# A change to a kernel

A Trainium2 kernel in Tile for eight cores. Each change is traced through the code before it is run; then its result is given, and at the end why.

## The inputs

From the reference program:

~~~python
D_MODEL = 1024
BATCH = 1
SEQ = 512
DEPTH = 1
RWKV_HEAD_DIM = 64
RWKV_HEADS = D_MODEL // (2 * RWKV_HEAD_DIM)
RWKV_WIDTH = RWKV_HEADS * RWKV_HEAD_DIM
DECAY_LORA = 64
ICLR_LORA = 64
GATE_LORA = 128
GN_EPS = 64e-5
N_DIR = 2
DA_HEAD_DIM = 64
DA_HEADS = D_MODEL // (4 * DA_HEAD_DIM)
DA_V_DIM = 2 * DA_HEAD_DIM
DA_QK_WIDTH = DA_HEADS * 2 * DA_HEAD_DIM
DA_V_WIDTH = DA_HEADS * DA_V_DIM
SUBLN_EPS = 1e-5
Q_BLOCK = 128
ROPE_THETA = 500000.0
ROPE_DIM = DA_HEAD_DIM // 4
D_FF = 4 * D_MODEL
PLE_DIM = 256
N_BRANCH = 2
RMS_EPS = 1e-6
RWKV_COLS = 3 * RWKV_WIDTH + N_DIR * DECAY_LORA + N_DIR * ICLR_LORA + GATE_LORA
DA_COLS = 2 * DA_QK_WIDTH + DA_V_WIDTH
GATE_COLS = N_BRANCH * D_MODEL
IN_COLS = RWKV_COLS + DA_COLS + GATE_COLS
kernel_name = "hybrid_rwkv7_diffattn_gated_encoder"
~~~

The reference program's inputs, by name, type and shape, before any split over the cores:

~~~text
x: bfloat16 [1, 512, 1024]
p: bfloat16 [1, 1, 512, 256]
norm_mix: bfloat16 [1, 1024]
w_in: bfloat16 [1, 1024, 5504]
shift_mu_prev: bfloat16 [1, 1920]
shift_mu_next: bfloat16 [1, 1920]
rwkv_w0: bfloat16 [1, 2, 512]
rwkv_w2: bfloat16 [1, 2, 64, 512]
rwkv_a0: bfloat16 [1, 2, 512]
rwkv_a2: bfloat16 [1, 2, 64, 512]
rwkv_g2: bfloat16 [1, 128, 512]
rwkv_k_k: bfloat16 [1, 512]
rwkv_k_a: bfloat16 [1, 512]
rwkv_r_k: bfloat16 [1, 8, 64]
rwkv_ln_w: bfloat16 [1, 512]
rwkv_ln_b: bfloat16 [1, 512]
rwkv_w_o: bfloat16 [1, 512, 1024]
da_lq1: bfloat16 [1, 64]
da_lk1: bfloat16 [1, 64]
da_lq2: bfloat16 [1, 64]
da_lk2: bfloat16 [1, 64]
da_subln_w: bfloat16 [1, 128]
da_w_o: bfloat16 [1, 512, 1024]
w_out: bfloat16 [1, 1024, 1024]
norm_ffn: bfloat16 [1, 1024]
w_ff1: bfloat16 [1, 1024, 4096]
w_ff2: bfloat16 [1, 4096, 1024]
norm_ple: bfloat16 [1, 1024]
w_ple_gate: bfloat16 [1, 1024, 1024]
w_ple_proj: bfloat16 [1, 256, 1024]
norm_final: bfloat16 [1024]
~~~

## The kernel

This version passes the check below. Parts that the changes do not touch are left out, as marked.

~~~python
import math
import numpy as np
import ml_dtypes
from concourse import mybir
import concourse.bass as bass
ALU = mybir.AluOpType
AF = mybir.ActivationFunctionType
BF = mybir.dt.bfloat16
F32 = mybir.dt.float32
ALL = ("core_a", "core_b", "hbm")
G8 = [list(range(8))]
def input_shard_spec():
    return {
        "x": (None, ALL, None),
        "p": (None, None, ALL, None),
        "rwkv_w0": (None, None, ALL),
        "rwkv_w2": (None, None, None, ALL),
        "rwkv_a0": (None, None, ALL),
        "rwkv_a2": (None, None, None, ALL),
        "rwkv_g2": (None, None, ALL),
        "rwkv_k_k": (None, ALL),
        "rwkv_k_a": (None, ALL),
# ... lines 23 to 28 left out
def _consts():
# ... lines 30 to 34 left out
    S, T = s[:, None], t[None, :]
    D = d[:, None]
    strict = np.where(D == 0, S < T, S > T).astype(np.float32)
    incl = np.where(D == 0, S <= T, S >= T).astype(np.float32)
    m4 = np.concatenate([strict, incl, strict, incl], axis=1)
    lv, lvt = [], []
    for l in (1, 2, 4, 8, 16, 32):
        same = (S // (2 * l)) == (T // (2 * l))
        lo = same & ((S // l) % 2 == 1) & ((T // l) % 2 == 0)
        hi = same & ((S // l) % 2 == 0) & ((T // l) % 2 == 1)
# ... lines 45 to 76 left out
def kernel(tc, ins, outs):
    nc = tc.nc
    PE, V, A, P, SP = nc.tensor, nc.vector, nc.scalar, nc.gpsimd, nc.sync
# ... lines 80 to 83 left out
    scanm_d = nc.inline_tensor(scanm_np)
    CE = math.exp(-0.5)
    with tc.sbuf_pool(name="sb", bufs=1) as sb, tc.psum_pool(name="ps", bufs=1) as pp:
        GROUPS = {
            "s0": ("loA", "hA"), "s1": ("hT", "f2_0"), "s2": ("w_gtb", "w_ff"), "s6": ("w_rw", "w_pg"), "s7": ("w_out", "fin"),
            "b0": ("thw", "lnv", "x1"), "b1": ("lw", "x2"), "b2": ("I_", "x3"), "b4": ("junk", "oo"),
            "d0": ("twd", "x1g"), "d1": ("tha", "n1_sq"), "d2": ("na", "x2g"), "d3": ("kf", "n2_sq"), "d4": ("sqk", "sq3"),
            "d5": ("dgk", "x3g"), "d6": ("kT", "mg"), "d7": ("warm", "mb"), "d8": ("prk", "dq"), "d10": ("e3", "yo"),
            "d11": ("sgd", "rv"), "f0": ("AM", "f1"), "f1": ("PTs", "fR0"), "t1": ("t1", "lno"), "t2": ("t2", "oR"),
            "zu": ("xn", "ZU"), "g0": ("ZR", "f2_1"), "g1": ("ZV", "f2_2"),
        }
        TAGS = {n: g for g, ns in GROUPS.items() for n in ns}
        ROT = {"Xr": 4, "Tmr": 4, "Umr": 4, "pe": 2, "u": 2, "dm": 2}
        def T(name, shape, dt=BF, rot=None):
            if rot:
                return sb.tile(shape, dt, name=name, tag=rot, bufs=ROT[rot])
            return sb.tile(shape, dt, name=name, tag=TAGS.get(name, name))
        def PS(tag, shape=(128, 512), dt=F32):
            return pp.tile(list(shape), dt, name="ps_" + tag, tag=tag, bufs={"r": 5, "o": 3}[tag])
        def nosync(after, before):
            tc.add_manual_dep(after.ins, before.ins.name,
                              mybir.DependencyInfo(mybir.DependencyClass.NoSync, mybir.DependencyReason.DATA), reason="order")
        tanhs = []
        def ld(dst, src, eng=SP):
            return eng.dma_start(out=dst, in_=src)
        def after(later, first):
            tc.add_manual_dep(later.ins, first.ins.name,
                              mybir.DependencyInfo(mybir.DependencyClass.Sync, mybir.DependencyReason.DATA), reason="queue")
            return later
        ET = mybir.EngineType
        with tc.manual_schedule(engines={ET.PE, ET.DVE, ET.Activation, ET.SP}):
            warm = T("warm", [128, 512])
            V.memset(warm[:], 0.0)
            psw = PS("o")
            for i in range(9):
                PE.matmul(psw[:], warm[:, 0:128], warm[:], start=True, stop=True)
            cst = T("cst", [128, big.shape[1]])
            pa = T("pa", [15, 128])
# ... lines 122 to 152 left out
            C = {k: cst[:, o:o + n] for k, (o, n) in offs.items()}
# ... lines 154 to 161 left out
            V.memset(ones[:], 1.0)
            m64 = T("m64", [64, 64])
            V.memset(m64[:], 1.0 / 64)
            m1024 = T("m1024", [128, 128])
            V.memset(m1024[:], 1.0 / 1024)
            m128 = T("m128", [128, 128])
            V.memset(m128[:], 1.0 / 128)
            scanm = T("scanm", [128, 512])
            V.memset(scanm[:], 1.0)
            V.memset(scanm[:, 0::64], 0.0)
            E1 = T("E1", [128, 8, 65])
            V.memset(E1[:, :, 0:1], 1.0)
            V.memset(E1[:, :, 64:65], 1.0)
            Pst = T("Pst", [128, 8, 64])
            V.memset(Pst[0:64, 0, :], 0.0)
            V.memset(Pst[64:128, 7, :], 0.0)
            def pad(name, M=128):
                u = T(name, [128, 514], rot="u")
                V.memset(u[0:M, 0:1], 0.0)
                V.memset(u[0:M, 513:514], 0.0)
                return u
            u_k, u_rv = pad("u_k", 64), pad("u_rv")
            ss = T("ss", [64, 1], F32)
            rs = T("rs", [64, 1], F32)
            junk = T("junk", [64, 1024])
            A.activation(junk[:], x_own[:], AF.Square, accum_out=ss[:])
            V.tensor_scalar(ss[:], ss[:], 1.0 / 1024, 1e-6, op0=ALU.mult, op1=ALU.add)
            P.tensor_tensor(rs[:], ss[:], nhalf[0:64, 0:1], op=ALU.pow)
            ps = PS("o", (128, 8), BF)
            PE.transpose(ps[:], pa[0:8, :], ident[0:8, 0:8])
            gmix = T("gmix", [128, 8], F32)
            V.tensor_copy(gmix[:], ps[:])
            epsc = T("epsc", [128, 4], F32)
            V.memset(epsc[:, 0:1], 64e-5)
            V.memset(epsc[:, 1:2], 1e-6)
            V.memset(epsc[:, 2:3], 1e-5)
            xn = T("xn", [64, 1024])
            V.tensor_scalar(xn[:], x_own[:], rs[:], None, op0=ALU.mult)
# ... lines 200 to 231 left out
            def wload(name, cols, k=8, src=None):
                t = T(name, [128, k, cols])
                ld(t[:], src)
                return t
# ... lines 236 to 269 left out
            MUP = {"wd": 8, "ad": 9, "gd": 10, "r": 40, "k": 41, "v": 42}
            MUN = {"wd": 11, "ad": 12, "gd": 13, "r": 43, "k": 44, "v": 45}
            KK, KA, LNW, LNB, RK, SUB, GF, GP, GO = 50, 51, 52, 53, 54, 14, 0, 8, 16
# ... lines 273 to 285 left out
            def cols(nm, sl):
                return (c0[sl, C0[nm]:C0[nm] + 1], pc[sl, MUP[nm]:MUP[nm] + 1], pc[sl, MUN[nm]:MUN[nm] + 1])
            def diag3(nm, base=None):
                out = []
                for j, col in enumerate(cols(nm, slice(0, 128))):
                    t = T(f"dg_{nm}{j}", [128, 128])
                    V.tensor_scalar(t[:], (ident if base is None else base[:]), col, None, op0=ALU.mult)
                    out.append(t[:])
                return out
            def diag_dup(nm):
                out = []
                for j, col in enumerate(cols(nm, slice(0, 64))):
                    t = T(f"dg_{nm}{j}", [64, 128])
                    V.tensor_scalar(t[:].rearrange("p (a b) -> p a b", a=2),
                                    ident[0:64, 0:64].unsqueeze(1).to_broadcast([64, 2, 64]), col, None, op0=ALU.mult)
                    out.append(t[:])
                return out
# ... lines 303 to 319 left out
            def proj_mm(ps, w, ks, M=128):
                for k in ks:
                    PE.matmul(ps[0:M, :].rearrange("p (r t) -> p r t", r=8), w[:, k, :], hTv[:, :, k, :],
                              start=(k == 0), stop=(k == 7))
            def shift(u, mats, rows, ps):
                for j, o in enumerate((1, 0, 2)):
                    PE.matmul(ps, mats[j], u[rows, o:o + 512], start=(j == 0), stop=(j == 2))
            def shift_lo(j, mats, tag="r"):
                ps = PS(tag)
                pv = ps[:].rearrange("p (r t) -> p r t", r=8)
                PE.matmul(pv, mats[0], loV[:, :, j, :], start=True, stop=False)
                PE.matmul(pv[:, :, 1:64], mats[1], loV[:, :, j, 0:63], start=False, stop=False)
                PE.matmul(pv[:, 1:8, 0:1], mats[1], loV[:, 0:7, j, 63:64], start=False, stop=False)
                PE.matmul(pv[:, :, 0:63], mats[2], loV[:, :, j, 1:64], start=False, stop=False)
                PE.matmul(pv[:, 0:7, 63:64], mats[2], loV[:, 1:8, j, 0:1], start=False, stop=True)
                return ps
            def ch(t):
                return t[:].rearrange("p (n c) -> p n c", n=8)
# ... lines 338 to 367 left out
            I_ = T("I_", [128, 512], F32)
# ... lines 369 to 378 left out
            WC = T("WC", [128, 8], F32)
            A.activation(WC[:], I_[:, 63::64], AF.Exp)
            dgk = T("dgk", [128, 4, 128])
            for t4 in range(4):
                V.tensor_scalar(dgk[:, t4, :], ident, rk4[:, t4:t4 + 1], None, op0=ALU.mult)
            ps_q = PS("o")
            proj_mm(ps_q, w_qk, range(0, 3))
            ps_b = PS("r")
            PE.matmul(ps_b[:], ones[:], dgk[:].rearrange("p a b -> p (a b)"), start=True, stop=True)
            proj_mm(ps_q, w_qk, range(3, 7))
            ZR = T("ZR", [128, 8, 2, 64])
            nbt = T("nbt", [128, 512])
            kkn = T("kkn", [128, 512])
            V.tensor_tensor(nbt[:], na[:], e3[:], op=ALU.mult)
            V.scalar_tensor_tensor(kkn[:], kT[:], pc[:, KK:KK + 1], ps_b[:], op0=ALU.mult, op1=ALU.mult)
            V.tensor_tensor(nbt[:], kkn[:], nbt[:], op=ALU.mult)
            hv = [slice(0, 64), slice(64, 128)]
            iv = [E1[0:64, :, 1:65], E1[64:128, :, 0:64]]
# ... lines 397 to 401 left out
            qk = T("qk", [128, 512])
            sgd = T("sgd", [128, 512])
            def quads(h):
                for j in range(4):
                    for lo_, hi in ((0, 64), (64, 128)):
                        yield j, h * 4 + j, lo_, hi, slice(j * 64, j * 64 + 64)
            def each():
                for n in range(8):
                    for d in range(2):
                        yield n, d * 64, d * 64 + 64
            def c4(ap):
                return ap.rearrange("p (n c) -> p n c", n=4)
            def bc(c, n=8):
                return c.unsqueeze(1).to_broadcast([128, n, 64])
            eye = C["eye2"]
            strict, incl = C["m4"][:, 0:64], C["m4"][:, 64:128]
            AB = T("AB", [128, 8, 64])
            Tm = T("Tm", [128, 8, 64])
            Um = T("Um", [128, 8, 64])
            pAB = []
            for h in range(2):
                pA = PS("r", (128, 256))
                for j, n, lo_, hi, cs in quads(h):
                    PE.matmul(pA[lo_:hi, cs], nbt[lo_:hi, n * 64:n * 64 + 64], ZR[lo_:hi, n, 0, :], start=True, stop=True)
                pB = PS("r", (128, 256))
                for j, n, lo_, hi, cs in quads(h):
                    PE.matmul(pB[lo_:hi, cs], ZR[lo_:hi, n, 0, :], nbt[lo_:hi, n * 64:n * 64 + 64], start=True, stop=True)
                pAB.append((pA, pB))
            def seed(h):
                hs = slice(h * 4, h * 4 + 4)
                pA, pB = pAB[h]
                V.tensor_tensor(AB[:, hs], c4(pA[:]), bc(strict, 4), op=ALU.mult)
                V.tensor_tensor(Tm[:, hs], c4(pB[:]), bc(C["ml"][:, 0:64], 4), op=ALU.mult)
                V.tensor_tensor(Tm[:, hs], Tm[:, hs], bc(eye, 4), op=ALU.add)
                V.transpose(Um[:, hs].rearrange("p n c -> p (n c)"), Tm[:, hs].rearrange("p n c -> p (n c)"))
            seed(0)
            kf = T("kf", [128, 512])
            kd = T("kd", [128, 512])
            kt = T("kt", [128, 512])
            prk = T("prk", [128, 512])
            nosync(P.tensor_scalar(kf[:], tha[:], hp[:, 2:3], hp[:, 3:4], op0=ALU.mult, op1=ALU.add), rk_pow)
            P.tensor_tensor(kd[:], kT[:], kf[:], op=ALU.mult)
            P.tensor_tensor(kt[:], kd[:], e3[:], op=ALU.mult)
            t1 = T("t1", [128, 512])
            t2 = T("t2", [128, 512])
            qr = T("qr", [64, 512])
            kr = T("kr", [64, 512])
            vd = T("vd_t", [128, 4, 128])
            vdT = T("vdT", [128, 512])
            AM = T("AM", [128, 8, 3, 64])
            ZV = T("ZV", [128, 8, 2, 64])
            Vt = T("Vt", [128, 8, 64])
            NBt = T("NBt", [128, 8, 64])
            KTt = T("KTt", [128, 8, 64])
            PTs = T("PTs", [128, 4, 512])
            gT = T("gT", [64, 512])
            bon = T("bon", [64, 512])
            gnA = T("gnA", [64, 512])
            gnB = T("gnB", [64, 512])
            S = {}
            def flat(t):
                return t[:].rearrange("p n c -> p (n c)")
            def f_v():
                ps_v = PS("r")
                shift(u_rv, dg["v"], slice(64, 128), ps_v[0:64, :])
                A.copy(vT[:], ps_v[0:64, :])
            def f_r():
                ps_r = PS("r")
                shift(u_rv, dg["r"], slice(0, 64), ps_r[:])
                A.copy(rT[:], ps_r[:])
                for h in hv:
                    P.tensor_tensor(ZR[h, :, 1, :], ch(rT)[h], iv[hv.index(h)], op=ALU.mult)
                P.tensor_tensor(prk[:], rT[:], kd[:], op=ALU.mult)
            def f_q():
                proj_mm(ps_q, w_qk, range(7, 8))
                A.copy(qk[:], ps_q[:])
            def f_rope():
                ps = PS("o")
                PE.matmul(ps[:], C["rotT"], qk[:], start=True, stop=True)
                V.tensor_tensor(t2[:], ps[:], C["sinT"], op=ALU.mult)
                P.tensor_tensor(t1[:], qk[:], C["cosT"], op=ALU.mult)
                P.tensor_tensor(qr[:], t1[0:64, :], t2[0:64, :], op=ALU.add)
                P.tensor_tensor(kr[:], t1[64:128, :], t2[64:128, :], op=ALU.add)
            def f_dv(ks):
                def f():
                    if ks[0] == 0:
                        S["dv"] = PS("o")
                    proj_mm(S["dv"], w_dv, ks)
                    if ks[-1] == 7:
                        A.copy(vdT[:], S["dv"][:])
                return f
            def f_dvt():
                ps = PS("o", (128, 512), BF)
                for tt in range(4):
                    PE.transpose(ps[:, tt * 128:tt * 128 + 128], vdT[:, tt * 128:tt * 128 + 128], ident)
                A.copy(vd[:].rearrange("p a b -> p (a b)"), ps[:])
            def f_am(i, src, idx, mask):
                def f():
                    ps = PS("r")
                    for n, lo_, hi in each():
                        PE.matmul(ps[lo_:hi, n * 64:n * 64 + 64], src[lo_:hi, n * 64:n * 64 + 64], ZR[lo_:hi, n, idx, :],
                                  start=True, stop=True)
                    V.tensor_tensor(AM[:, :, i, :], ch(ps), bc(mask), op=ALU.mult)
                return f
            def f_vt():
                ps = PS("r")
                for n, lo_, hi in each():
                    PE.matmul(ps[lo_:hi, n * 64:n * 64 + 64], vT[:, n * 64:n * 64 + 64], cen[:], start=True, stop=True)
                A.copy(flat(Vt), ps[:])
            def f_tr(dst, src):
                def f():
                    ps = PS("r", (128, 512), BF)
                    for n, lo_, hi in each():
                        PE.transpose(ps[lo_:hi, n * 64:n * 64 + 64], src(n, lo_, hi), ident[lo_:hi, lo_:hi])
                    A.copy(dst, ch(ps))
                return f
            def f_akv():
                ps = PS("r")
                for n, lo_, hi in each():
                    PE.matmul(ps[lo_:hi, n * 64:n * 64 + 64], AM[lo_:hi, n, 1, :], Vt[lo_:hi, n, :], start=True, stop=True)
                A.copy(ZV[:, :, 1, :], ch(ps))
            def f_gd():
                ps = shift_lo(2, dg["gd"], "o")
                A.activation(sgd[:], ps[:], AF.Tanh, scale=0.5)
                P.tensor_scalar(sgd[:], sgd[:], 0.5, 0.5, op0=ALU.mult, op1=ALU.add)
            def f_g2():
                ps = PS("o")
                PE.matmul(ps[0:64, :], g2[:], sgd[:], start=True, stop=True)
                A.copy(gT[:], ps[0:64, :])
                P.tensor_scalar(gnA[:], gT[:], pc[0:64, LNW:LNW + 1], None, op0=ALU.mult)
            def f_bon():
                ps = PS("o")
                PE.matmul(ps[0:64, :], rkw[:], prk[:], start=True, stop=True)
                V.tensor_tensor(bon[:], ps[0:64, :], vT[:], op=ALU.mult)
                V.scalar_tensor_tensor(gnB[:], bon[:], pc[0:64, LNB:LNB + 1], gT[:], op0=ALU.add, op1=ALU.mult)
            def f_sc(qt):
                def f():
                    S["s", qt] = PS("o")
                    PE.matmul(S["s", qt][:], qr[:, qt * 128:qt * 128 + 128], kr[:], start=True, stop=True)
                return f
            def f_mx(qt):
                def f():
                    mx = T(f"mx{qt}", [128, 1], F32)
                    V.reduce_max(mx[:], S["s", qt][:], axis=mybir.AxisListType.X)
                    V.tensor_scalar(mx[:], mx[:], -0.125, None, op0=ALU.mult)
                    pe = S["p", qt] = T(f"pe{qt}", [128, 512], rot="pe")
                    sm = S["m", qt] = T(f"sm{qt}", [128, 1], F32)
                    A.activation(pe[:], S["s", qt][:], AF.Exp, scale=0.125, bias=mx[:], accum_out=sm[:])
                return f
            def f_nm(qt):
                def f():
                    sm = S["m", qt]
                    dm = S["d", qt] = T(f"dm{qt}", [128, 128], rot="dm")
                    P.tensor_tensor(sm[:], sm[:], neg1[:], op=ALU.pow)
                    P.tensor_scalar(dm[:], ident, sm[:], None, op0=ALU.mult)
                return f
            def f_tp(qt):
                def f():
                    ps = PS("o")
                    for kt_ in range(4):
                        PE.matmul(ps[:, kt_ * 128:kt_ * 128 + 128], S["p", qt][:, kt_ * 128:kt_ * 128 + 128], S["d", qt][:],
                                  start=True, stop=True)
                    A.copy(PTs[:, :, qt * 128:qt * 128 + 128], ps[:].rearrange("p (a b) -> p a b", a=4))
                return f
            gates = T("gates", [128, 16, 64])
            GS = {}
            def f_gate(w, hf, i0, i1):
                def f():
                    if i0 == 0:
                        GS[hf] = PS("o")
                    ps = GS[hf]
                    for i in range(i0, i1):
                        m, k = i // 8, i % 8
                        PE.matmul(ps[:, m * 64:m * 64 + 64], w[:, k, m * 128:m * 128 + 128], hO[:, k, :], start=(k == 0), stop=(k == 7))
                    if i1 == 64 and hf:
                        f_gt(hf)
                return f
            def f_gt(hf):
                A.activation(gates[:, hf * 8:hf * 8 + 8].rearrange("p m t -> p (m t)"), GS[hf][:], AF.Tanh, scale=0.5)
            pph = T("pph", [128, 512])
            def f_pph():
                ps = PS("o", (128, 128), BF)
                for k in range(2):
                    PE.transpose(ps[:, k * 64:k * 64 + 64], p_own[:, k * 128:k * 128 + 128], ident[0:64, 0:64])
                pT = T("pT", [128, 128])
                A.copy(pT[:], ps[:])
                ps = PS("o")
                for m in range(8):
                    for k in range(2):
                        PE.matmul(ps[:, m * 64:m * 64 + 64], w_pp[:, k, m * 128:m * 128 + 128], pT[:, k * 64:k * 64 + 64],
                                  start=(k == 0), stop=(k == 1))
                A.activation(pph[:], ps[:], AF.Copy, scale=0.5)
            ls = T("ls", [128, 4], F32)
            lt = T("lt", [128, 2, 64], F32)
            def f_lam():
                P.tensor_tensor(lt[:], lam4[:, 0::2, :], lam4[:, 1::2, :], op=ALU.mult)
                V.reduce_sum(ls[:, 0:2], lt[:], axis=mybir.AxisListType.X)
                A.activation(ls[:, 0:2], ls[:, 0:2], AF.Exp)
                P.tensor_tensor(ls[:, 2:3], ls[:, 1:2], ls[:, 0:1], op=ALU.subtract)
                P.tensor_scalar(ls[:, 3:4], ls[:, 2:3], -0.2, None, op0=ALU.add)
            def gb(i0, i1):
                return f_gate(w_gtb, 1, i0, i1)
            def ga(i0, i1):
                return f_gate(w_gta, 0, i0, i1)
            fills = [
                [f_v, lambda: seed(1)],
                [f_tr(ZV[:, :, 0, :], lambda n, a, b: ZR[a:b, n, 0, :]), f_r],
                [f_vt, f_q],
                [f_am(1, kt, 0, strict), gb(0, 8)],
                [f_rope, gb(8, 20)],
                [f_akv, gb(20, 30)],
                [f_tr(NBt[:], lambda n, a, b: nbt[a:b, n * 64:n * 64 + 64]), gb(30, 40)],
                [f_tr(KTt[:], lambda n, a, b: kt[a:b, n * 64:n * 64 + 64]), gb(40, 50)],
                [f_sc(0), gb(50, 64)],
                [f_gd],
            ]
            Th, Uh = [Tm[:, 0:4, :], Tm[:, 4:8, :]], [Um[:, 0:4, :], Um[:, 4:8, :]]
            def pflat(ap):
                return ap.rearrange("p n c -> p (n c)")
            for li in range(1, 6):
                for h in range(2):
                    Tc = Th[h]
                    X = T(f"X{li}_{h}", [128, 4, 64], rot="Xr")
# ... lines 625 to 627 left out
                    if li > 1:
                        Uc = T(f"Um{li}_{h}", [128, 4, 64], rot="Umr")
                        V.transpose(pflat(Uc[:]), pflat(Tc))
                        Uh[h] = Uc[:]
                    Uc = Uh[h]
                    V.tensor_tensor(X[:], c4(ps[:]), bc(C["ml"][:, li * 64:li * 64 + 64], 4), op=ALU.mult)
                    for f in fills[(li - 1) * 2 + h]:
                        f()
                    src, lhs = (Tc, Uc) if li < 5 else (Uc, X)
                    psn = PS("r", (128, 256))
                    PE.matmul(psn[:], ident, pflat(src), start=True, stop=False)
                    for j, n, lo_, hi, cs in quads(h):
                        rhs = X[lo_:hi, j, :] if li < 5 else Uc[lo_:hi, j, :]
                        PE.matmul(psn[lo_:hi, cs], lhs[lo_:hi, j, :], rhs, start=False, stop=(j == 3))
                    Tn = T(f"Tm{li}_{h}", [128, 4, 64], rot="Tmr")
                    A.copy(Tn[:], c4(psn[:]))
                    if li < 5:
                        Th[h] = Tn[:]
                    else:
                        Uh[h] = Tn[:]
            f_am(0, nbt, 1, incl)()
            ZU = T("ZU", [128, 8, 2, 64])
            for q in range(2):
                ps = PS("r")
                for j in range(4):
                    n = q * 4 + j
                    for lo_, hi in ((0, 64), (64, 128)):
                        PE.matmul(ps[lo_:hi, j * 128:j * 128 + 128], Uh[q][lo_:hi, j, :],
                                  ZV[lo_:hi, n].rearrange("p a b -> p (a b)"), start=True, stop=True)
                if q:
                    A.copy(ZU[:, q * 4:q * 4 + 4].rearrange("p n a b -> p (n a b)"), ps[:])
                else:
                    V.tensor_copy(ZU[:, q * 4:q * 4 + 4].rearrange("p n a b -> p (n a b)"), ps[:])
            f_dv(range(0, 3))()
            f_mx(0)()
            f_nm(0)()
            psg = PS("r")
            for n, lo_, hi in each():
                PE.matmul(psg[lo_:hi, n * 64:n * 64 + 64], ZU[lo_:hi, n, 0, :], NBt[lo_:hi, n, :], start=True, stop=True)
            GT = T("GT", [128, 8, 64])
            V.tensor_tensor(GT[:], ch(psg), bc(eye), op=ALU.add)
            psh = PS("r")
            for n, lo_, hi in each():
                i = (7 - n) if lo_ else n
                if i < 7:
                    PE.matmul(psh[lo_:hi, i * 64:i * 64 + 64], NBt[lo_:hi, n, :], ZU[lo_:hi, n, 1, :], start=True, stop=False)
                    PE.matmul(psh[lo_:hi, i * 64:i * 64 + 64], KTt[lo_:hi, n, :], Vt[lo_:hi, n, :], start=False, stop=True)
            H = T("H", [128, 7, 64])
            A.copy(H[:].rearrange("p n c -> p (n c)"), psh[:, 0:448])
            QT = T("QT", [128, 8, 64])
            def f_qt():
                psq = PS("r")
                for n, lo_, hi in each():
                    PE.matmul(psq[lo_:hi, n * 64:n * 64 + 64], ZU[lo_:hi, n, 0, :], AM[lo_:hi, n, 0, :], start=True, stop=True)
                V.tensor_tensor(QT[:], ch(psq), ZR[:, :, 1, :], op=ALU.add)
            oT = T("oT", [128, 512])
            def f_pv():
                ps_o = PS("o")
                for kt_ in range(4):
                    PE.matmul(ps_o[:], vd[:, kt_, :], PTs[:, kt_, :], start=(kt_ == 0), stop=(kt_ == 3))
                A.copy(oT[:], ps_o[:])
            def f_pc2():
                ps = PS("o", (128, 24), BF)
                PE.transpose(ps[:], pa2[:], ident[0:24, 0:24])
                V.tensor_copy(pc2[:], ps[:])
            pc2 = T("pc2", [128, 24], F32)
            ones32 = T("ones32", [64, 128], F32)
            w_ff = T("w_ff", [128, 8192])
            w_f1 = w_ff[:, 0:4096].rearrange("p (k f) -> p k f", k=8)
            w_f2 = w_ff[:, 4096:8192].rearrange("p (k f) -> p k f", k=4)
            ld(w_f1, ins["w_ff1"][0].rearrange("(k p) f -> p k f", p=128))
            V.memset(ones32[:], 1.0)
            steps = [
                [f_sc(1), f_dv(range(3, 5))],
                [f_mx(1), f_nm(1), f_dv(range(5, 8)), f_tp(0)],
                [f_sc(2), f_dvt, f_g2],
                [f_mx(2), f_nm(2), f_sc(3), f_tp(1)],
                [f_mx(3), f_nm(3), f_qt],
                [f_tp(2), f_am(2, kt, 1, incl)],
                [f_tp(3)],
            ]
            Pse = T("Pse", [128, 7, 64])
            for i in range(7):
                if i == 0:
                    ph = H[:, 0, :]
                else:
                    psh = PS("r", (128, 64))
                    for lo_, hi, n in ((0, 64, i), (64, 128, 7 - i)):
                        PE.matmul(psh[lo_:hi, :], ident[lo_:hi, lo_:hi], H[lo_:hi, i, :], start=True, stop=False)
                        PE.matmul(psh[lo_:hi, :], GT[lo_:hi, n, :], Pse[lo_:hi, i, :], start=False, stop=True)
                    ph = psh[:]
                if i < 6:
                    V.tensor_scalar(Pse[:, i + 1, :], ph, WC[:, i:i + 1], None, op0=ALU.mult)
                    P.tensor_copy(Pst[0:64, i + 1, :], Pse[0:64, i + 1, :])
                    P.tensor_copy(Pst[64:128, 6 - i, :], Pse[64:128, i + 1, :])
                else:
                    V.tensor_scalar(Pst[0:64, 7, :], ph[0:64], WC[0:64, i:i + 1], None, op0=ALU.mult)
                    V.tensor_scalar(Pst[64:128, 0, :], ph[64:128], WC[64:128, i:i + 1], None, op0=ALU.mult)
                for f in steps[i]:
                    f()
            psy = PS("r")
            for n in (1, 2, 3, 4, 5, 6, 0, 7):
                o = psy[0:64, n * 64:n * 64 + 64]
                PE.matmul(o, ZU[:, n, 1, :], AM[:, n, 0, :], start=True, stop=False)
                PE.matmul(o, Vt[:, n, :], AM[:, n, 2, :], start=False, stop=False)
                PE.matmul(o, Pst[:, n, :], QT[:, n, :], start=False, stop=True)
            dq = T("dq", [64, 512])
            A.activation(dq[:], psy[0:64, :], AF.Square)
            f_pv()
            f_bon()
            f_pc2()
            f_lam()
            A.preload_act_table_set("natural_log_exp_and_others")
            def a2a(name, src, shape):
                t = T(name, shape)
                with tc.collective(replica_groups=G8, shared_outs=[t[:]], sems=1) as cc:
                    (r,) = cc.sems
                    inc = cc.remote_dma_broadcast_einops(t[:], src, remote_sem=r, rearrange="R p S f -> S p R f")
                    cc.wait_inc(r, inc, acquire=[t[:]])
                return t
            oR = a2a("oR", oT[:].rearrange("p (s f) -> p s f", s=8), [128, 8, 64])
            ps = PS("r")
            PE.matmul(ps[0:64, :], m64[:], dq[:], start=True, stop=True)
            lnv = T("lnv", [64, 512], F32)
            A.activation(lnv[:], ps[0:64, :], AF.Ln, bias=epsc[0:64, 0:1])
            rv = T("rv", [64, 512])
            A.activation(rv[:], lnv[:], AF.Exp, scale=-0.5)
            yo = T("yo", [64, 512])
            for i in range(0, 64, 32):
                ga(i, i + 32)()
            od = T("od", [128, 4, 64])
            V.scalar_tensor_tensor(od[:], oR[:, 1::2, :], ls[:, 3:4], oR[:, 0::2, :], op0=ALU.mult, op1=ALU.add)
            oq = T("oq", [128, 256])
            odf = od[:].rearrange("p a b -> p (a b)")
            V.tensor_tensor(oq[:], odf, odf, op=ALU.mult)
            V.tensor_tensor(yo[:], psy[0:64, :], rv[:], op=ALU.mult)
            V.tensor_tensor(yo[:], yo[:], gnA[:], op=ALU.mult)
            yo_ev = V.tensor_tensor(yo[:], yo[:], gnB[:], op=ALU.add)
            yR = a2a("yR", yo[:].rearrange("p (s f) -> p s f", s=8), [64, 8, 64])
            after(ld(w_f2, ins["w_ff2"][0].rearrange("(k p) f -> p k f", p=128)), yo_ev)
            ps = PS("o")
            PE.matmul(ps[:, 0:256], m128[:], oq[:], start=True, stop=True)
            lno = T("lno", [128, 256], F32)
            A.activation(lno[:], ps[:, 0:256], AF.Ln, bias=epsc[:, 2:3])
            A.activation(lno[:], lno[:], AF.Exp, scale=-0.5)
            A.preload_act_table_set("exp_and_others")
            f_gt(0)
            on = T("on", [128, 4, 64])
            V.scalar_tensor_tensor(on[:].rearrange("p a b -> p (a b)"), odf, hp[:, 4:5], lno[:], op0=ALU.mult, op1=ALU.mult)
            ps = PS("o")
            for m in range(8):
                for k in range(4):
                    PE.matmul(ps[:, m * 64:m * 64 + 64], w_do[:, k, m * 128:m * 128 + 128], on[:, k, :], start=(k == 0), stop=(k == 3))
            mb = T("mb", [128, 512])
            V.scalar_tensor_tensor(mb[:], gates[:, 8:16].rearrange("p m t -> p (m t)"), 1.0, ps[:], op0=ALU.add, op1=ALU.mult)
            yP = T("yP", [128, 4, 64])
            V.tensor_copy(yP[0:64], yR[:, 0::2, :])
            A.copy(yP[64:128], yR[:, 1::2, :])
            ps = PS("r")
            for m in range(8):
                for k in range(4):
                    PE.matmul(ps[:, m * 64:m * 64 + 64], w_ro[:, k, m * 128:m * 128 + 128], yP[:, k, :], start=(k == 0), stop=(k == 3))
            mg = T("mg", [128, 512])
            V.scalar_tensor_tensor(mg[:], gates[:, 0:8].rearrange("p m t -> p (m t)"), 1.0, ps[:], op0=ALU.add, op1=ALU.mult)
            V.tensor_tensor(mg[:], mg[:], mb[:], op=ALU.add)
        def small_mm(w, rhs):
            ps = PS("r")
            for m in range(8):
                for k in range(8):
                    PE.matmul(ps[:, m * 64:m * 64 + 64], w[:, k, m * 128:m * 128 + 128], rhs[:, k * 64:k * 64 + 64],
                              start=(k == 0), stop=(k == 7))
            return ps
        def meansq(name, xf):
            sq = T(name + "_sq", [128, 512])
            A.activation(sq[:], xf[:], AF.Square)
            ps = PS("o", (128, 64))
            for k in range(8):
                PE.matmul(ps[:], m1024[:], sq[:, k * 64:k * 64 + 64], start=(k == 0), stop=(k == 7))
            return ps
        def gcol(c):
            return pc2[:, c:c + 8].unsqueeze(2).to_broadcast([128, 8, 64])
        def bt(t):
            return t[:].unsqueeze(1).to_broadcast([128, 8, 64])
        x1 = T("x1", [128, 512], F32)
        x1g = T("x1g", [128, 512])
        hA = T("hA", [128, 2, 8, 256])
        with tc.collective(replica_groups=G8, shared_outs=[hA[:]], sems=2) as cc:
            incs = []
            for hf in range(2):
                ps = PS("r", (128, 256))
                hs = slice(hf * 256, hf * 256 + 256)
                for m in range(4):
                    c = (hf * 4 + m) * 128
                    for k in range(8):
                        PE.matmul(ps[:, m * 64:m * 64 + 64], w_out[:, k, c:c + 128], mg[:, k * 64:k * 64 + 64],
                                  start=(k == 0), stop=(k == 7))
                V.scalar_tensor_tensor(x1[:, hs], ps[:], 0.5, xT[:, hs], op0=ALU.mult, op1=ALU.add)
                x1g_ev = V.tensor_tensor(x1g[:, hs].rearrange("p (m t) -> p m t", m=4), x1[:, hs].rearrange("p (m t) -> p m t", m=4),
                                gcol(GF)[:, hf * 4:hf * 4 + 4, :], op=ALU.mult)
                incs.append(cc.remote_dma_broadcast_einops(hA[:, hf], x1g[:, hs], remote_sem=cc.sems[hf], repeat="R p f -> S p R f"))
            for hf in range(2):
                cc.wait_inc(cc.sems[hf], incs[hf], acquire=[hA[:, hf]])
        f_pph()
        w_pg = T("w_pg", [128, 8, 1024])
        after(ld(w_pg[:], ins["w_ple_gate"][0].rearrange("(k p) f -> p k f", p=128)), x1g_ev)
        ps = meansq("n1", x1)
        r2 = T("r2", [128, 64], F32)
        V.tensor_scalar(r2[:], ps[:], 1e-6, None, op0=ALU.add)
        V.reciprocal(r2[:], r2[:])
        hAv = hA[:].rearrange("p h r (k t) -> p h r k t", k=4)
        f1 = T("f1", [128, 4, 512])
        pf = [PS("r") for m in range(4)]
        for hf in range(2):
# ... lines 841 to 844 left out
        for m in range(4):
            A.activation(f1[:, m, :], pf[m][:], AF.Relu)
            V.tensor_tensor(f1[:, m, :], f1[:, m, :], f1[:, m, :], op=ALU.mult)
        PCS = [(0, 4), (4, 6), (6, 8)]
        fR = [T(f"fR{i}", [128, 8, (b - a) * 64]) for i, (a, b) in enumerate(PCS)]
        f2 = [T(f"f2_{i}", [128, 8, b - a, 64]) for i, (a, b) in enumerate(PCS)]
        with tc.collective(replica_groups=G8, shared_outs=[t[:] for t in fR], sems=3) as cc:
            incs = []
            for i, (a, b) in enumerate(PCS):
                for m in range(a, b):
                    ps = PS("o" if m % 2 else "r")
                    for k in range(4):
                        f_mm = PE.matmul(ps[:], w_f2[:, k, m * 128:m * 128 + 128], f1[:, k, :], start=(k == 0), stop=(k == 3))
                    if m % 2:
                        A.copy(f2[i][:, :, m - a, :], ch(ps))
                    else:
                        V.tensor_copy(f2[i][:, :, m - a, :], ch(ps))
                incs.append(cc.remote_dma_broadcast_einops(fR[i][:], f2[i][:].rearrange("p s m t -> p s (m t)"),
                                                           remote_sem=cc.sems[i], rearrange="R p S f -> S p R f"))
            for i in range(3):
                cc.wait_inc(cc.sems[i], incs[i], acquire=[fR[i][:]])
        x2g = T("x2g", [128, 512])
        x2 = T("x2", [128, 512], F32)
        x2p = T("x2p", [128, 512], F32)
        sq2 = T("n2_sq", [128, 512])
        ps2 = PS("o", (64, 4))
        pg = [PS("r", (128, 256)) for _ in range(2)]
        def v4(ap):
            return ap.rearrange("p (m t) -> p m t", m=4)
        for i, (a, b) in enumerate(PCS):
# ... lines 875 to 877 left out
            for r in range(8):
                mm = PE.matmul(ps[:], ident, fR[i][:, r, :], start=(r == 0), stop=(r == 7))
                if r == 0:
                    nosync(mm, f_mm)
            def vm(ap):
                return ap.rearrange("p (m t) -> p m t", t=64)
            V.tensor_tensor(vm(x2[:, hs]), vm(ps[:]), r2[:].unsqueeze(1).to_broadcast([128, b - a, 64]), op=ALU.mult)
            V.tensor_tensor(x2[:, hs], x2[:, hs], x1[:, hs], op=ALU.add)
            A.activation(sq2[:, hs], x2[:, hs], AF.Square)
            V.tensor_tensor(vm(x2g[:, hs]), vm(x2[:, hs]), gcol(GP)[:, a:b, :], op=ALU.mult)
            P.tensor_tensor(x2p[:, hs], x2[:, hs], pph[:, hs], op=ALU.add)
            for mh in range(2):
                for m in range(4):
                    for k in range(a, b):
                        c = (mh * 4 + m) * 128
                        PE.matmul(pg[mh][:, m * 64:m * 64 + 64], w_pg[:, k, c:c + 128], x2g[:, k * 64:k * 64 + 64],
                                  start=(k == 0 and m == 0), stop=(k == 7 and m == 3))
                if mh == 0:
# ... lines 896 to 902 left out
        ps = PS("o", (128, 64))
# ... lines 904 to 908 left out
        sq3 = T("sq3", [128, 512])
        x3g = T("x3g", [128, 512])
# ... lines 911 to 940 left out
~~~

## The check

Each version is built for the chip and then run in the instruction-level simulator with its race detector on. The run must end, and the outputs must be finite and agree with the reference within bounds. A version can fail by a data race, a semaphore race, a deadlock, NaN or inf, wrong values, a read of memory that it has not written, or a refusal by the build. The simulator fills memory that was never written with NaN and refuses most reads of bytes that still belong to an earlier tile. Tile gives a tile its slot at its first write; tiles of one tag take their slots in the order in which the code first writes them, while other ready work may be reordered; a deadlock over slots is found when the kernel is built.

## Change 1, to the kernel above

~~~diff
--- before.py
+++ after.py
@@ -87,13 +87,13 @@
         GROUPS = {
             "s0": ("loA", "hA"), "s1": ("hT", "f2_0"), "s2": ("w_gtb", "w_ff"), "s6": ("w_rw", "w_pg"), "s7": ("w_out", "fin"),
             "b0": ("thw", "lnv", "x1"), "b1": ("lw", "x2"), "b2": ("I_", "x3"), "b4": ("junk", "oo"),
-            "d0": ("twd", "x1g"), "d1": ("tha", "n1_sq"), "d2": ("na", "x2g"), "d3": ("kf", "n2_sq"), "d4": ("sqk", "sq3"),
-            "d5": ("dgk", "x3g"), "d6": ("kT", "mg"), "d7": ("warm", "mb"), "d8": ("prk", "dq"), "d10": ("e3", "yo"),
-            "d11": ("sgd", "rv"), "f0": ("AM", "f1"), "f1": ("PTs", "fR0"), "t1": ("t1", "lno"), "t2": ("t2", "oR"),
+            "d0": ("twd", "dq", "x1g"), "d1": ("tha", "n1_sq"), "d2": ("na", "x2g"), "d3": ("kf", "n2_sq"), "d4": ("sqk", "rv", "sq3"),
+            "d5": ("dgk", "x3g"), "d6": ("kT", "mg"), "d7": ("warm", "mb"), "d8": ("prk",), "d10": ("e3", "yo"),
+            "d11": ("sgd",), "f0": ("AM", "f1"), "f1": ("PTs", "fR0"), "t1": ("t1", "lno"), "t2": ("t2", "oR"),
             "zu": ("xn", "ZU"), "g0": ("ZR", "f2_1"), "g1": ("ZV", "f2_2"),
         }
         TAGS = {n: g for g, ns in GROUPS.items() for n in ns}
-        ROT = {"Xr": 4, "Tmr": 4, "Umr": 4, "pe": 2, "u": 2, "dm": 2}
+        ROT = {"Xr": 4, "Tmr": 4, "Umr": 4, "pe": 4, "u": 2, "dm": 4}
         def T(name, shape, dt=BF, rot=None):
             if rot:
                 return sb.tile(shape, dt, name=name, tag=rot, bufs=ROT[rot])
@@ -172,9 +172,6 @@
             E1 = T("E1", [128, 8, 65])
             V.memset(E1[:, :, 0:1], 1.0)
             V.memset(E1[:, :, 64:65], 1.0)
-            Pst = T("Pst", [128, 8, 64])
-            V.memset(Pst[0:64, 0, :], 0.0)
-            V.memset(Pst[64:128, 7, :], 0.0)
             def pad(name, M=128):
                 u = T(name, [128, 514], rot="u")
                 V.memset(u[0:M, 0:1], 0.0)
@@ -441,7 +438,7 @@
             prk = T("prk", [128, 512])
             nosync(P.tensor_scalar(kf[:], tha[:], hp[:, 2:3], hp[:, 3:4], op0=ALU.mult, op1=ALU.add), rk_pow)
             P.tensor_tensor(kd[:], kT[:], kf[:], op=ALU.mult)
-            P.tensor_tensor(kt[:], kd[:], e3[:], op=ALU.mult)
+            kt_op = P.tensor_tensor(kt[:], kd[:], e3[:], op=ALU.mult)
             t1 = T("t1", [128, 512])
             t2 = T("t2", [128, 512])
             qr = T("qr", [64, 512])
@@ -456,8 +453,6 @@
             PTs = T("PTs", [128, 4, 512])
             gT = T("gT", [64, 512])
             bon = T("bon", [64, 512])
-            gnA = T("gnA", [64, 512])
-            gnB = T("gnB", [64, 512])
             S = {}
             def flat(t):
                 return t[:].rearrange("p n c -> p (n c)")
@@ -528,12 +523,10 @@
                 ps = PS("o")
                 PE.matmul(ps[0:64, :], g2[:], sgd[:], start=True, stop=True)
                 A.copy(gT[:], ps[0:64, :])
-                P.tensor_scalar(gnA[:], gT[:], pc[0:64, LNW:LNW + 1], None, op0=ALU.mult)
             def f_bon():
                 ps = PS("o")
                 PE.matmul(ps[0:64, :], rkw[:], prk[:], start=True, stop=True)
                 V.tensor_tensor(bon[:], ps[0:64, :], vT[:], op=ALU.mult)
-                V.scalar_tensor_tensor(gnB[:], bon[:], pc[0:64, LNB:LNB + 1], gT[:], op0=ALU.add, op1=ALU.mult)
             def f_sc(qt):
                 def f():
                     S["s", qt] = PS("o")
@@ -541,12 +534,15 @@
                 return f
             def f_mx(qt):
                 def f():
-                    mx = T(f"mx{qt}", [128, 1], F32)
+                    mx = S["x", qt] = T(f"mx{qt}", [128, 1], F32)
                     V.reduce_max(mx[:], S["s", qt][:], axis=mybir.AxisListType.X)
                     V.tensor_scalar(mx[:], mx[:], -0.125, None, op0=ALU.mult)
+                return f
+            def f_ex(qt):
+                def f():
                     pe = S["p", qt] = T(f"pe{qt}", [128, 512], rot="pe")
                     sm = S["m", qt] = T(f"sm{qt}", [128, 1], F32)
-                    A.activation(pe[:], S["s", qt][:], AF.Exp, scale=0.125, bias=mx[:], accum_out=sm[:])
+                    A.activation(pe[:], S["s", qt][:], AF.Exp, scale=0.125, bias=S["x", qt][:], accum_out=sm[:])
                 return f
             def f_nm(qt):
                 def f():
@@ -594,7 +590,7 @@
             ls = T("ls", [128, 4], F32)
             lt = T("lt", [128, 2, 64], F32)
             def f_lam():
-                P.tensor_tensor(lt[:], lam4[:, 0::2, :], lam4[:, 1::2, :], op=ALU.mult)
+                nosync(P.tensor_tensor(lt[:], lam4[:, 0::2, :], lam4[:, 1::2, :], op=ALU.mult), kt_op)
                 V.reduce_sum(ls[:, 0:2], lt[:], axis=mybir.AxisListType.X)
                 A.activation(ls[:, 0:2], ls[:, 0:2], AF.Exp)
                 P.tensor_tensor(ls[:, 2:3], ls[:, 1:2], ls[:, 0:1], op=ALU.subtract)
@@ -610,10 +606,10 @@
                 [f_am(1, kt, 0, strict), gb(0, 8)],
                 [f_rope, gb(8, 20)],
                 [f_akv, gb(20, 30)],
-                [f_tr(NBt[:], lambda n, a, b: nbt[a:b, n * 64:n * 64 + 64]), gb(30, 40)],
-                [f_tr(KTt[:], lambda n, a, b: kt[a:b, n * 64:n * 64 + 64]), gb(40, 50)],
-                [f_sc(0), gb(50, 64)],
-                [f_gd],
+                [f_tr(NBt[:], lambda n, a, b: nbt[a:b, n * 64:n * 64 + 64]), gb(30, 42), f_lam],
+                [f_tr(KTt[:], lambda n, a, b: kt[a:b, n * 64:n * 64 + 64]), f_am(2, kt, 1, incl), gb(42, 50)],
+                [f_am(0, nbt, 1, incl), gb(50, 64)],
+                [f_dv(range(0, 3)), f_sc(0)],
             ]
             Th, Uh = [Tm[:, 0:4, :], Tm[:, 4:8, :]], [Um[:, 0:4, :], Um[:, 4:8, :]]
             def pflat(ap):
@@ -645,7 +641,6 @@
                         Th[h] = Tn[:]
                     else:
                         Uh[h] = Tn[:]
-            f_am(0, nbt, 1, incl)()
             ZU = T("ZU", [128, 8, 2, 64])
             for q in range(2):
                 ps = PS("r")
@@ -658,9 +653,8 @@
                     A.copy(ZU[:, q * 4:q * 4 + 4].rearrange("p n a b -> p (n a b)"), ps[:])
                 else:
                     V.tensor_copy(ZU[:, q * 4:q * 4 + 4].rearrange("p n a b -> p (n a b)"), ps[:])
-            f_dv(range(0, 3))()
+            f_dv(range(3, 6))()
             f_mx(0)()
-            f_nm(0)()
             psg = PS("r")
             for n, lo_, hi in each():
                 PE.matmul(psg[lo_:hi, n * 64:n * 64 + 64], ZU[lo_:hi, n, 0, :], NBt[lo_:hi, n, :], start=True, stop=True)
@@ -674,6 +668,10 @@
                     PE.matmul(psh[lo_:hi, i * 64:i * 64 + 64], KTt[lo_:hi, n, :], Vt[lo_:hi, n, :], start=False, stop=True)
             H = T("H", [128, 7, 64])
             A.copy(H[:].rearrange("p n c -> p (n c)"), psh[:, 0:448])
+            f_ex(0)()
+            f_dv(range(6, 8))()
+            f_gd()
+            f_nm(0)()
             QT = T("QT", [128, 8, 64])
             def f_qt():
                 psq = PS("r")
@@ -697,16 +695,30 @@
             w_f2 = w_ff[:, 4096:8192].rearrange("p (k f) -> p k f", k=4)
             ld(w_f1, ins["w_ff1"][0].rearrange("(k p) f -> p k f", p=128))
             V.memset(ones32[:], 1.0)
+            def f_y(*ns):
+                def f():
+                    if "y" not in S:
+                        S["y"] = PS("r")
+                    for n in ns:
+                        o = S["y"][0:64, n * 64:n * 64 + 64]
+                        PE.matmul(o, ZU[:, n, 1, :], AM[:, n, 0, :], start=True, stop=False)
+                        PE.matmul(o, Vt[:, n, :], AM[:, n, 2, :], start=False, stop=False)
+                        PE.matmul(o, Pst[:, n, :], QT[:, n, :], start=False, stop=True)
+                return f
+            def pre_ln():
+                A.preload_act_table_set("natural_log_exp_and_others")
             steps = [
-                [f_sc(1), f_dv(range(3, 5))],
-                [f_mx(1), f_nm(1), f_dv(range(5, 8)), f_tp(0)],
-                [f_sc(2), f_dvt, f_g2],
-                [f_mx(2), f_nm(2), f_sc(3), f_tp(1)],
-                [f_mx(3), f_nm(3), f_qt],
-                [f_tp(2), f_am(2, kt, 1, incl)],
-                [f_tp(3)],
+                [],
+                [f_qt, f_sc(1)],
+                [f_mx(1), f_ex(1), f_nm(1), f_sc(2)],
+                [f_mx(2), f_ex(2), f_nm(2), f_sc(3), f_y(3, 4)],
+                [f_mx(3), f_ex(3), f_nm(3), pre_ln, f_tp(0), f_y(2, 5)],
+                [f_dvt, f_tp(1), f_y(1, 6)],
+                [f_y(0, 7)],
             ]
-            Pse = T("Pse", [128, 7, 64])
+            Pst = T("Pst", [128, 8, 64])
+            V.memset(Pst[0:64, 0, :], 0.0)
+            V.memset(Pst[64:128, 7, :], 0.0)
             for i in range(7):
                 if i == 0:
                     ph = H[:, 0, :]
@@ -714,30 +726,27 @@
                     psh = PS("r", (128, 64))
                     for lo_, hi, n in ((0, 64, i), (64, 128, 7 - i)):
                         PE.matmul(psh[lo_:hi, :], ident[lo_:hi, lo_:hi], H[lo_:hi, i, :], start=True, stop=False)
-                        PE.matmul(psh[lo_:hi, :], GT[lo_:hi, n, :], Pse[lo_:hi, i, :], start=False, stop=True)
+                        PE.matmul(psh[lo_:hi, :], GT[lo_:hi, n, :], Pst[lo_:hi, n, :], start=False, stop=True)
                     ph = psh[:]
-                if i < 6:
-                    V.tensor_scalar(Pse[:, i + 1, :], ph, WC[:, i:i + 1], None, op0=ALU.mult)
-                    P.tensor_copy(Pst[0:64, i + 1, :], Pse[0:64, i + 1, :])
-                    P.tensor_copy(Pst[64:128, 6 - i, :], Pse[64:128, i + 1, :])
-                else:
-                    V.tensor_scalar(Pst[0:64, 7, :], ph[0:64], WC[0:64, i:i + 1], None, op0=ALU.mult)
-                    V.tensor_scalar(Pst[64:128, 0, :], ph[64:128], WC[64:128, i:i + 1], None, op0=ALU.mult)
+                V.tensor_scalar(Pst[0:64, i + 1, :], ph[0:64], WC[0:64, i:i + 1], None, op0=ALU.mult)
+                V.tensor_scalar(Pst[64:128, 6 - i, :], ph[64:128], WC[64:128, i:i + 1], None, op0=ALU.mult)
                 for f in steps[i]:
                     f()
-            psy = PS("r")
-            for n in (1, 2, 3, 4, 5, 6, 0, 7):
-                o = psy[0:64, n * 64:n * 64 + 64]
-                PE.matmul(o, ZU[:, n, 1, :], AM[:, n, 0, :], start=True, stop=False)
-                PE.matmul(o, Vt[:, n, :], AM[:, n, 2, :], start=False, stop=False)
-                PE.matmul(o, Pst[:, n, :], QT[:, n, :], start=False, stop=True)
+            psy = S["y"]
             dq = T("dq", [64, 512])
             A.activation(dq[:], psy[0:64, :], AF.Square)
+            f_tp(2)()
+            ps = PS("r")
+            PE.matmul(ps[0:64, :], m64[:], dq[:], start=True, stop=True)
+            lnv = T("lnv", [64, 512], F32)
+            A.activation(lnv[:], ps[0:64, :], AF.Ln, bias=epsc[0:64, 0:1])
+            rv = T("rv", [64, 512])
+            A.activation(rv[:], lnv[:], AF.Exp, scale=-0.5)
+            f_tp(3)()
             f_pv()
+            f_g2()
             f_bon()
             f_pc2()
-            f_lam()
-            A.preload_act_table_set("natural_log_exp_and_others")
             def a2a(name, src, shape):
                 t = T(name, shape)
                 with tc.collective(replica_groups=G8, shared_outs=[t[:]], sems=1) as cc:
@@ -746,23 +755,17 @@
                     cc.wait_inc(r, inc, acquire=[t[:]])
                 return t
             oR = a2a("oR", oT[:].rearrange("p (s f) -> p s f", s=8), [128, 8, 64])
-            ps = PS("r")
-            PE.matmul(ps[0:64, :], m64[:], dq[:], start=True, stop=True)
-            lnv = T("lnv", [64, 512], F32)
-            A.activation(lnv[:], ps[0:64, :], AF.Ln, bias=epsc[0:64, 0:1])
-            rv = T("rv", [64, 512])
-            A.activation(rv[:], lnv[:], AF.Exp, scale=-0.5)
             yo = T("yo", [64, 512])
-            for i in range(0, 64, 32):
-                ga(i, i + 32)()
+            ga(0, 64)()
+            f_pph()
             od = T("od", [128, 4, 64])
             V.scalar_tensor_tensor(od[:], oR[:, 1::2, :], ls[:, 3:4], oR[:, 0::2, :], op0=ALU.mult, op1=ALU.add)
             oq = T("oq", [128, 256])
             odf = od[:].rearrange("p a b -> p (a b)")
             V.tensor_tensor(oq[:], odf, odf, op=ALU.mult)
             V.tensor_tensor(yo[:], psy[0:64, :], rv[:], op=ALU.mult)
-            V.tensor_tensor(yo[:], yo[:], gnA[:], op=ALU.mult)
-            yo_ev = V.tensor_tensor(yo[:], yo[:], gnB[:], op=ALU.add)
+            V.scalar_tensor_tensor(yo[:], yo[:], pc[0:64, LNW:LNW + 1], bon[:], op0=ALU.mult, op1=ALU.add)
+            yo_ev = V.scalar_tensor_tensor(yo[:], yo[:], pc[0:64, LNB:LNB + 1], gT[:], op0=ALU.add, op1=ALU.mult)
             yR = a2a("yR", yo[:].rearrange("p (s f) -> p s f", s=8), [64, 8, 64])
             after(ld(w_f2, ins["w_ff2"][0].rearrange("(k p) f -> p k f", p=128)), yo_ev)
             ps = PS("o")
@@ -827,7 +830,6 @@
                 incs.append(cc.remote_dma_broadcast_einops(hA[:, hf], x1g[:, hs], remote_sem=cc.sems[hf], repeat="R p f -> S p R f"))
             for hf in range(2):
                 cc.wait_inc(cc.sems[hf], incs[hf], acquire=[hA[:, hf]])
-        f_pph()
         w_pg = T("w_pg", [128, 8, 1024])
         after(ld(w_pg[:], ins["w_ple_gate"][0].rearrange("(k p) f -> p k f", p=128)), x1g_ev)
         ps = meansq("n1", x1)
~~~

### Trace

1. The diff in order.
 - GROUPS: `dq` moves from d8 to d0, `rv` from d11 to d4.
 - ROT: `pe` and `dm` go from 2 slots to 4.
 - `Pst` and its memsets move to just before the state loop.
 - `kt_op` names an existing instruction.
 - `gnA`, `gnB` and their two writers go.
 - `f_mx` is split into `f_mx` and `f_ex`, with `S["x", qt]` carrying the bias.
 - `f_lam` moves into a fill with an order edge behind `kt_op`.
 - Fills: both incl `f_am` calls, the first `f_dv` and `f_sc(0)` are placed there; `f_gd` leaves.
 - After ZU: `f_dv(3..5)`, `f_mx(0)`, later `f_ex(0)`, `f_dv(6..7)`, `f_gd`, `f_nm(0)`.
 - `f_y` builds `S["y"]` (tag r) inside the steps; `pre_ln` moves the table preload.
 - `Pse` goes; matmuls read `Pst`.
 - The lnv/rv chain, `f_tp(2)`, `f_tp(3)` and `f_g2` are reordered.
 - `ga(0, 64)` and `f_pph` run before `od`; `yo` is formed by two `scalar_tensor_tensor`.

2. Does the state loop read the right `Pst` bytes? Trip i writes `Pst[0:64, i + 1, :]` and `Pst[64:128, 6 - i, :]`. Trip i reads `Pst[lo_:hi, n, :]` with n = i low and n = 7-i high.
 - i=1: low 1, high 6, both written at i=0.
 - i=3: low 3 and high 4, written at i=2 (2+1 and 6-2).
 - i=6: low 6 and high 1, written at i=5.
 Trip 0 reads `H[:, 0, :]` only. The removed `Pse[:, i + 1]` held these same products, with `WC[:, i:i + 1]` applied to both halves. The memsets fill low 0 and high 7, before the loop on the same V. This mapping is exact.

3. Is each `f_y(n)` issued after both halves of `Pst[:, n]`? Low n comes from trip n-1, high n from trip 6-n.
 - n=3: trips 2 and 3. n=4: trips 3 and 2. Both are called in `steps[3]`.
 - n=2 and 5 end at trip 4, n=1 and 6 at trip 5, n=0 and 7 at trip 6.
 Steps run after the writes of their own trip, so every read follows its writer in the code, where Tile takes the dependency. `QT` is written in `steps[1]` by `f_qt`. `AM[:, :, 0]` and `AM[:, :, 2]` come from the fills, and `Vt` and `ZU` are earlier.

4. Can eight groups in one bank spoil each other now that they are spread out? The Trainium skill's PSUM page says a start clears written-bits over the bank and touched quadrants, leaving data. Each n runs start, middle, stop consecutively on PE before the next n starts, so no group is open when bits are cleared. The intervening `psh` and `f_tp` writes go to other tiles, hence other banks. `dq` reads only after all eight.

5. Slots of PSUM tag o (3).
 - `GS[1]` opens at fill 3 and is evacuated by `f_gt(1)` inside `gb(50, 64)`, fill 8.
 - Fill 9 takes `S["dv"]` and `S["s",0]`; `f_gd` takes a third.
 - The reader `f_ex(0)` and the `vdT` copy are issued without needing a fourth.
 - `steps[1]` takes s1, whose slot is freed by `f_ex(0)` or the copy. Then s2 follows ex(1), s3 follows ex(2), and `f_tp(0)` follows ex(3).
 - Later `GS[0]` stays open across two `f_pph` tiles and the m128 tile. The first `f_pph` tile is freed by the `pT` copy, the second by the `pph` activation, both issued before the m128 tile.
 No allocation waits on a release that PE reaches later.

6. Tag r (5). Seeds hold `pA`, `pB` of h=1 until `seed(1)` in fill 0, unchanged. The fills add one-shot tiles, each with its reader issued at once. `S["y"]` is held from `steps[3]` to the `yo` multiply; meanwhile only `psh` and the m64 tile pass through four other slots. The next users are `yP`'s product and beyond, after the multiply.

7. SBUF tags: is a sharer overwritten while live?
 - `dq` now precedes `f_bon`, which reads `prk`. With d8 shared, `dq` would wait on a later reader, but d8 is now `("prk",)`.
 - `rv` now precedes `f_g2`, which reads `sgd`; d11 is now only `sgd`.
 - d0 is `twd`, `dq`, `x1g`: the m64 matmul ends `dq` well before `x1g`. d4 is `sqk`, `rv`, `sq3`: `rv` is last read in `yo`, before `sq3`.
 The first writes of `twd` and `sqk` lie in left-out lines; their use belongs to the projection and normalisation preceding the printed part, and nothing printed reads them again.
 `lnv` after `thw` and before `x1` keeps its order.

8. Space per partition: `pe` adds 2×1024 and `dm` 2×256, in all 2560 bytes; `gnA`, `gnB` and `Pse` remove 1024+1024+896 = 2944. Growth is negative.

9. Softmax rotation. With four slots, pe0 to pe3 and dm0 to dm3 coexist until `f_tp(0)` to `f_tp(3)`. With two, pe2 would have waited for `f_tp(0)` issued later on PE; `"pe": 4` and `"dm": 4` close it. `S["x", qt]` is set by `f_mx` before every `f_ex`, and `f_nm(0)` follows `f_ex(0)`, which writes `sm`.

10. Does `f_lam` in fill 6 risk a cycle? A's Exp waits for V's `reduce_sum`, which waits for the P product. P is not among the manually ordered engines. The edge puts the product after `kt_op`, whose operands are made earlier, so it points backward only. `lam4` was loaded before the old call and no printed line between loads it; its load is in left-out lines. `ls` columns keep their writers until `od`.

11. The dv accumulation now runs k = 0..2, 3..5, 6..7: start at 0, stop at 7, and the copy when `ks[-1] == 7`. `f_dvt` in `steps[5]` follows that copy. `f_pv` comes after all four `f_tp`.

12. Activation tables. `pre_ln` follows ex(3), and `f_gd`'s Tanh and `f_lam`'s Exp are earlier. After it come copies, Square, Ln and Exp. The Trainium skill places exp and ln together in that set and says cheap functions fill every set; it also says the back end puts a load before an activation needing one. `f_gt(0)` comes after the exp preload, and `ga(0, 64)` with hf=0 does not call it.

13. Values of `yo`: formerly y·rv·(g·LNW) + (bon+LNB)·g. Now (y·rv·LNW + bon + LNB)·g, the same expression. All tensor operands start at partition 0 in SBUF, with one PSUM input in the first product. `gT` and `bon` are written by `f_g2` and `f_bon` before, and `sgd` by `f_gd`. `prk` reads are unchanged.

14. `f_pph` earlier needs `p_own` and `w_pp`. Their loads are in left-out lines; no printed load of either follows the new position. Its reader `x2p` is far later.

15. Weighing: no step leaves a fault. The riskiest new access is the matmul on `Pst[lo_:hi, n, :]` in the recurrence, closed by the paired writes at `i + 1` and `6 - i`. Next is tag reuse for `dq` and `rv`, closed by the new GROUPS rows. A pass is expected.

Verdict before the run: it passes the check (chance of passing: 86 in 100).

### Result

The version passed the check.

## Why change 1 passed

A near version deadlocked:

~~~text
concourse.bass_interp.DeadlockException: Deadlock detected!
Tile dq_1249 (needed by I-1250, InstActivation from kernel.py::737) is waiting for a slot of tag 'd8' of pool 'sb' (bufs=1); all of that tag's slots are held by prk_501.
If the tiles on a line above must be live at the same time, raise bufs= for their tag or give some of them another tag.
Core 0, ins I-1256, InstTensorCopy from kernel.py::560 deadlocked waiting for instruction I-1250, InstActivation from kernel.py::737 to start in instruction I-1256
Core 0, ins I-1262, InstTensorCopy from kernel.py::560 deadlocked waiting for instruction I-1256, InstTensorCopy from kernel.py::560 to start in instruction I-1262
[cut]
~~~

From that version to this one (the hunks that bear on the fault; 4 others are left out):

~~~diff
--- before.py
+++ after.py
@@ -88,7 +88,7 @@
             "s0": ("loA", "hA"), "s1": ("hT", "f2_0"), "s2": ("w_gtb", "w_ff"), "s6": ("w_rw", "w_pg"), "s7": ("w_out", "fin"),
             "b0": ("thw", "lnv", "x1"), "b1": ("lw", "x2"), "b2": ("I_", "x3"), "b4": ("junk", "oo"),
-            "d0": ("twd", "x1g"), "d1": ("tha", "n1_sq"), "d2": ("na", "x2g"), "d3": ("kf", "n2_sq"), "d4": ("sqk", "sq3"),
-            "d5": ("dgk", "x3g"), "d6": ("kT", "mg"), "d7": ("warm", "mb"), "d8": ("prk", "dq"), "d10": ("e3", "yo"),
-            "d11": ("sgd", "rv"), "f0": ("AM", "f1"), "f1": ("PTs", "fR0"), "t1": ("t1", "lno"), "t2": ("t2", "oR"),
+            "d0": ("twd", "dq", "x1g"), "d1": ("tha", "n1_sq"), "d2": ("na", "x2g"), "d3": ("kf", "n2_sq"), "d4": ("sqk", "rv", "sq3"),
+            "d5": ("dgk", "x3g"), "d6": ("kT", "mg"), "d7": ("warm", "mb"), "d8": ("prk",), "d10": ("e3", "yo"),
+            "d11": ("sgd",), "f0": ("AM", "f1"), "f1": ("PTs", "fR0"), "t1": ("t1", "lno"), "t2": ("t2", "oR"),
             "zu": ("xn", "ZU"), "g0": ("ZR", "f2_1"), "g1": ("ZV", "f2_2"),
         }
@@ -736,6 +736,12 @@
             dq = T("dq", [64, 512])
             A.activation(dq[:], psy[0:64, :], AF.Square)
-            for q in (1, 2, 3):
-                f_tp(q)()
+            f_tp(2)()
+            ps = PS("r")
+            PE.matmul(ps[0:64, :], m64[:], dq[:], start=True, stop=True)
+            lnv = T("lnv", [64, 512], F32)
+            A.activation(lnv[:], ps[0:64, :], AF.Ln, bias=epsc[0:64, 0:1])
+            rv = T("rv", [64, 512])
+            A.activation(rv[:], lnv[:], AF.Exp, scale=-0.5)
+            f_tp(3)()
             f_pv()
             f_g2()
~~~

The easiest place to break is the slot `dq` takes. `A.activation(dq[:], psy[0:64, :], AF.Square)` now stands ahead of the copies of `f_tp(2)` and `f_tp(3)` on the scalar engine, while `prk` is last read by the matmul in `f_bon`, later on the tensor engine. The lines that keep it right put `dq` in d0 and leave `"d8": ("prk",)`.

The near version kept `"d8": ("prk", "dq")`. Its message says `dq_1249` waits for d8, held by `prk_501`, and that the copies I-1256 and I-1262 sit behind I-1250. The rest of the ring is cut; from the code it is likely this: `f_pv` needs `PTs` from the `f_tp` copies, `f_bon` follows `f_pv` on the tensor engine, and only `f_bon` frees `prk`.

The original kernel shared d8 too, but there `f_tp(3)` ran in the steps, so its copy preceded `dq` and `f_bon` could reach its matmul.

`rv` needs the same care: it now precedes `f_tp(3)` and `f_g2`, the last reader of `sgd`. Left in d11 it would close a similar ring (not run); `"d11": ("sgd",)` prevents that. The deciding rule, from the message and the code: a one-slot tag waits for its holder's last reader, and that reader must not depend on anything queued behind the waiter on a manually ordered engine.

On a chip. No chip run of this version is shown, and a pass in the simulator leaves that open.

The trace in hindsight. The forecast was right. One word in step 7 is wrong; Step 7 decided it: it states that `dq` now precedes the `f_bon` that reads `prk`, that a shared d8 would wait on a later reader, and the same for `rv` and `sgd`. Its "now" is wrong for `dq`, which already preceded `f_bon` in the original; what is new is that `f_tp(2)` and `f_tp(3)` come after `dq`. It did not follow the ring through the `f_tp` copies and `f_pv`. Recounts agree: 2560 bytes added against 2944 removed, and the `Pst` pairs at `i + 1` and `6 - i`. Steps 7, 10 and 14 rested partly on left-out lines (first writes of `twd` and `sqk`, loads of `lam4`, `p_own` and `w_pp`); the pass settles those for the simulator only.

To carry over. When a manually ordered instruction is moved ahead of others on its engine, check each one-slot tag it writes: the previous holder's last reader must not depend on anything queued behind that instruction.
